# A change to a kernel

A Trainium2 kernel in raw Bass. Each change is traced through the code before it is run; then its result is given, and at the end why.

## The inputs

From the reference program:

~~~python
D_MODEL = 1024
BATCH = 1
SEQ = 256
DEPTH = 2
N_MIXERS = 2
N_A_LAYERS = (DEPTH + 1) // 2
N_B_LAYERS = DEPTH // 2
N_HEADS = 16
HEAD_DIM = 64
N_KV_HEADS = 4
GROUP = N_HEADS // N_KV_HEADS
IDX_HEADS = 8
IDX_DIM = 64
TOPK_MAX = 256
Q_BLOCK = 128
Q_W = N_HEADS * HEAD_DIM
KV_W = N_KV_HEADS * HEAD_DIM
IQ_W = IDX_HEADS * IDX_DIM
DSA_WIDTHS = (Q_W, KV_W, KV_W, IQ_W, IDX_DIM, IDX_HEADS)
DSA_IN = sum(DSA_WIDTHS)
DSA_SPLITS = tuple(int(s) for s in np.cumsum(DSA_WIDTHS)[:-1])
RWKV_HEAD = 64
RWKV_HEADS = D_MODEL // RWKV_HEAD
DECAY_LORA = 64
AAA_LORA = 64
GATE_LORA = 160
GN_EPS = 64e-5
D_FF = 2816
N_MOD = 9
RMS_EPS = 1e-6
kernel_name = "hybrid_dsa_rwkv7_macaron_adaln"
~~~

The reference program's inputs, by name, type and shape:

~~~text
x: float32 [1, 256, 1024]
c: float32 [1, 1024]
ada_w: float32 [2, 1024, 9216]
ada_b: float32 [2, 9216]
ffn_w_gu: float32 [2, 2, 1024, 5632]
ffn_w_down: float32 [2, 2, 2816, 1024]
dsa_w_in: float32 [1, 1024, 2120]
dsa_q_norm: float32 [1, 64]
dsa_k_norm: float32 [1, 64]
dsa_ik_norm: float32 [1, 64]
dsa_w_out: float32 [1, 1024, 1024]
rwkv_mu: float32 [1, 6, 1024]
rwkv_w_rkv: float32 [1, 3, 1024, 1024]
rwkv_w0: float32 [1, 1024]
rwkv_w1: float32 [1, 1024, 64]
rwkv_w2: float32 [1, 64, 1024]
rwkv_a0: float32 [1, 1024]
rwkv_a1: float32 [1, 1024, 64]
rwkv_a2: float32 [1, 64, 1024]
rwkv_g1: float32 [1, 1024, 160]
rwkv_g2: float32 [1, 160, 1024]
rwkv_k_k: float32 [1, 1024]
rwkv_k_a: float32 [1, 1024]
rwkv_r_k: float32 [1, 16, 64]
rwkv_ln_w: float32 [1, 1024]
rwkv_ln_b: float32 [1, 1024]
rwkv_w_out: float32 [1, 1024, 1024]
~~~

## The kernel

This version passes the check below. Parts that the changes do not touch are left out, as marked.

~~~python
from contextlib import ExitStack
import concourse.bass as bass
from concourse import mybir
P = 128
F32 = mybir.dt.float32
F32R = mybir.dt.float32r
BF16 = mybir.dt.bfloat16
ALU = mybir.AluOpType
ACT = mybir.ActivationFunctionType
AX = mybir.AxisListType
RMS_EPS = 1e-6
def trunk(nc, a, out):
    SEQ, D = a["x"].shape[1:]
    TT = SEQ // P
    KD = D // P
    FF = a["ffn_w_down"].shape[2]
    FB = 256
    NB = FF // FB
    HD = 64
    QH = a["dsa_w_out"].shape[1] // HD
    KVH = 4
# ... lines 22 to 33 left out
    HALF = 512
    NMOD = a["ada_w"].shape[2] // D
    HV = NMOD * D // HALF
    assert TT == 2 and KD == 8 and FF == NB * FB and NB == 11
    FFN_BLOCK0 = (0, 18, 29, 48)
    ADA_FRONT = 4
    FRONT = ((2, 0), (0, 2), (3, 1), (1, 3))
    FRONT_PIECES = (4, 2, 2, 4)
    ON_PE = 2
    ADA_FFN = ((4, 10), (17, 10), (27, 9), (36, 0))
    ADA_DSA = 14
    ctx = ExitStack()
    with ctx:
# ... lines 47 to 99 left out
        ada_raw = place("ada_raw", [P, 4, 2, HALF])
        ada_acc = place("ada_acc", [P, HALF])
        ada_bias = place("ada_bias", [P, HALF])
        spare_at = top["at"]
        front = place("front", [P, ADA_FRONT, KD, HALF], at=gu_hi_at)
        front_bias = place("front_bias", [P, ADA_FRONT, HALF], at=ada_at)
# ... lines 106 to 161 left out
        S = place("S", [P, KD, HD], at=r0 + 16384)
# ... lines 163 to 176 left out
        consts = sem("consts")
        c_in = sem("c_in")
# ... lines 179 to 183 left out
        ada_in = [sem(f"ada_in_{i}") for i in range(4)]
        bias_in = sem("bias_in")
        front_in = [[sem(f"front_in_{j}_{i}") for i in range(FRONT_PIECES[j])] for j in range(ADA_FRONT)]
        front_step = sem("front_step")
        ada_step = sem("ada_step")
        ada_sum = sem("ada_sum")
        mods_ready = sem("mods_ready")
# ... lines 191 to 196 left out
        d_done = [sem("d_done_0"), sem("d_done_1")]
# ... lines 198 to 305 left out
        ada_w = a["ada_w"].rearrange("l (k p) n -> l p k n", p=P)
# ... lines 307 to 310 left out
        GROUPS = [(0, "ik", None, 0), (1, "iq", 0, 0), (2, "iq", 1, 0), (3, "q", 0, 0), (6, "q", 0, 4), (7, "k", 0, 0),
# ... lines 312 to 319 left out
        def slice_of(f, b):
            v0 = ADA_FFN[f][0]
            if isinstance(b, int):
                return divmod(v0 + b, HV)
            layer = (v0 + 3) // HV
            return layer, b + (v0 - layer * HV)
        def run_blocks(eng, f, step):
            for first, count, loop in blocks_of(f):
                nv = ADA_FFN[f][1]
                if not loop:
                    for b in range(first, first + count):
                        step(b, b % 2, b < nv)
                else:
                    with eng.Fori(first, first + count - 1, 2) as b:
                        step(b, first % 2, first < nv)
                        step(b + 1, (first + 1) % 2, first < nv)
        def group_norm(eng, t, chained):
# ... lines 337 to 341 left out
            for d in range(2):
                ds = slice(d * HALF, (d + 1) * HALF)
                chained(eng.tensor_tensor(gn_sq[:], y_tok[:, t, ds], y_tok[:, t, ds], ALU.mult))
# ... lines 345 to 347 left out
        def group_scale(eng, t, chained):
# ... lines 349 to 353 left out
            vh = v_tok[:, t, :].rearrange("p (h c) -> p h c", c=HD)
            bonus = rstat[:, t * RH:(t + 1) * RH].unsqueeze(2).broadcast_to([P, RH, HD])
            chained(eng.tensor_tensor(vh, vh, bonus, ALU.mult))
            chained(eng.tensor_tensor(y, y, v_tok[:, t, :], ALU.add))
            for d in range(2):
                ds = slice(d * HALF, (d + 1) * HALF)
                eng.tensor_tensor(y_tok[:, t, ds], y_tok[:, t, ds], g_tok[:, t, ds], ALU.mult).then_inc(m_ready[t], 1)
        block = ctx.enter_context(nc.Block())
        @block.sync
        def _(sp):
            x = a["x"].rearrange("b (t p) d -> p (b t) d", p=P)
            sp.dma_start(ccol[:], a["c"].rearrange("b (k p) -> p (b k)", p=P)).then_inc(c_in, 16)
            sp.wait_ge(consts, 1)
            sp.dma_start(front_bias[0:1, :, :].rearrange("p v n -> p (v n)"), a["ada_b"][0:1, 0:ADA_FRONT * HALF]
                         ).then_inc(c_in, 16)
            def load_front(j):
                hv, slot = FRONT[j]
                n = KD // FRONT_PIECES[j]
                for i in range(FRONT_PIECES[j]):
                    sp.dma_start(front[:, slot, n * i:n * i + n, :],
                                 ada_w[0, :, n * i:n * i + n, hv * HALF:(hv + 1) * HALF]).then_inc(front_in[j][i], 16)
            load_front(0)
            sp.dma_start(h[:], x).then_inc(h_in, 16)
            load_front(1)
            load_front(2)
            def slot_free(n, i, first):
                if not first:
                    sp.wait_ge(split[i], n)
            def load_block(n, i, left, right, first=False):
                slot_free(n, i, first)
                dst = raw[:, i, :].rearrange("p (k g c) -> p k g c", k=4, g=2)
                sp.dma_start(dst[:, :, 0, :], left).then_inc(raw_in[i], 16)
                sp.dma_start(dst[:, :, 1, :], right).then_inc(raw_in[i], 16)
            def load_mixer_block(n, w, cols, buf=raw, free=False):
                width = cols.stop - cols.start
                for i in range(2):
                    slot_free(n, i, free)
                    dst = buf[:, i, 0:4 * width].rearrange("p (k c) -> p k c", k=4)
                    src = w.rearrange("(k p) c -> p k c", p=P)
# ... lines 393 to 398 stand in the diff
                        sp.dma_start(head_gain[e * HD:(e + 1) * HD, i:i + 1], a[name].rearrange("l c -> c l")
# ... lines 400 to 405 stand in the diff
                layer, j = divmod(f, 2)
                n0 = FFN_BLOCK0[f]
                def gate_up(b, n):
                    for i in range(2):
                        if f == 0 and isinstance(b, int) and b == 0 and i == 1:
                            load_front(3)
                        rows = ffn_gu[layer, j, :, 4 * i:4 * i + 4, :, bass.ds(b * FB, FB)]
                        load_block(n, i, rows[:, :, 0, :], rows[:, :, 1, :], isinstance(n, int) and n == 0)
                def step(b, odd, ada):
                    if isinstance(b, int) and b == 0:
                        gate_up(0, n0)
                    gate_up(b + 1, n0 + b + 1)
# ... lines 418 to 423 stand in the diff
                    sp.wait_ge(d_done[1], f * NB)
                sp.dma_start(last_raw[:], ffn_dn[layer, j, :, 2 * NB - 2:2 * NB, :]).then_inc(last_in, 16)
            def rwkv(q):
                for i in range(6):
                    sp.dma_start(mu[:, i, :], a["rwkv_mu"][0, i:i + 1, :].rearrange("o (k p) -> p (o k)", p=P)
                                 ).then_inc(rwkv_in, 16)
                for i, name in enumerate(("rwkv_w0", "rwkv_a0", "rwkv_k_k", "rwkv_k_a")):
                    sp.dma_start(cols[:, i, :], a[name].rearrange("o (k p) -> p (o k)", p=P)).then_inc(rwkv_in, 16)
                r_k = a["rwkv_r_k"].rearrange("o (k e) c -> (o e c) k", e=2)
                sp.dma_start(cols[:, 4, :], r_k).then_inc(rwkv_in, 16)
                load_mixer_block(V_BLOCK, a["rwkv_w_rkv"][0, 2], slice(0, HALF))
                sp.wait_ge(ada_step, (36 - ADA_FRONT) * KD)
                sp.wait_ge(d_done[1], 3 * NB)
                for name, dst in (("rwkv_w1", w1), ("rwkv_a1", a1), ("rwkv_g1", g1)):
                    sp.dma_start(dst[:], a[name][0].rearrange("(k p) n -> p k n", p=P)).then_inc(lora1_in, 16)
                sp.wait_ge(uT_ready, 4)
                sp.dma_start(wa2[0:WA, :], a["rwkv_w2"][0]).then_inc(lora2_in, 16)
                sp.dma_start(wa2[WA:2 * WA, :], a["rwkv_a2"][0]).then_inc(lora2_in, 16)
                sp.dma_start(g2[:, 0, :], a["rwkv_g2"][0, 0:P, :]).then_inc(lora2_in, 16)
                sp.dma_start(g2[0:GL - P, 1, :], a["rwkv_g2"][0, P:GL, :]).then_inc(lora2_in, 16)
                load_mixer_block(V_BLOCK + 1, a["rwkv_w_rkv"][0, 2], slice(HALF, D))
                for j in range(2):
                    for i in range(2):
                        load_mixer_block(R_BLOCK + 2 * j + i, a["rwkv_w_rkv"][0, j], slice(i * HALF, (i + 1) * HALF))
                blocks = [(t, c) for t in range(TT) for c in range(4)]
                def dram_block(i, t, c):
                    rows = slice((4 * t + c) * RH, (4 * t + c + 1) * RH)
                    return inv_dram[i][rows, :].rearrange("h (s u) -> s h u", s=CH)
                def sbuf_block(t, c):
                    return inv[c * CH:(c + 1) * CH, t, :, c * CH:(c + 1) * CH]
                sp.wait_ge(ba_out, 8)
                for t, c in blocks:
                    sp.dma_start(dram_block(0, t, c), sbuf_block(t, c)).then_inc(inv_saved, 16)
                sp.wait_ge(inv_saved, 16 * len(blocks))
                sp.wait_ge(tok_out, 12)
                sp.dma_start(inv_in[:].rearrange("p s u -> p (s u)"), inv_dram[0]).then_inc(inv_loaded, 16)
                sp.wait_ge(inv_made, 1)
                sp.dma_start(inv_dram[1], inv_out[:].rearrange("p s u -> p (s u)")).then_inc(inv_stored, 16)
                sp.wait_ge(inv_stored, 16)
# ... lines 463 to 472 left out
            ffn(0)
            dsa()
            ffn(1)
            ffn(2)
            rwkv(4)
            ffn(3)
            out_rows = out.rearrange("b (t p) d -> p (b t) d", p=P)
            for i in range(4):
                t, d = divmod(i, 2)
                sp.wait_ge(h_ready, 4 * 5 + i + 1)
                sp.dma_start(out_rows[:, t, d * HALF:(d + 1) * HALF], h[:, t, d * HALF:(d + 1) * HALF]
                             ).then_inc(stored, 16)
            sp.wait_ge(stored, 4 * 16)
        @block.gpsimd
        def _(pool):
            nc.gpsimd.memset(front_bias[:], 0.0).then_inc(consts, 1)
            nc.gpsimd.memset(stat[:, 8:9], RMS_EPS).then_inc(consts, 1)
            nc.gpsimd.memset(ident[:], 0.0).then_inc(consts, 1)
            nc.gpsimd.memset(ones[:], 1.0).then_inc(consts, 1)
            nc.gpsimd.memset(ada_bias[:], 0.0).then_inc(consts, 1)
            pool.wait_ge(consts, 5)
            nc.gpsimd.affine_select(out=ident[:], in_=ident[:], compare_op=ALU.not_equal, fill=1.0, base=0,
                                    pattern=[[-1, P]], channel_multiplier=1).then_inc(consts, 1)
            def causal(made, counts, buf, fill, masked):
                for t in range(TT):
                    pool.wait_ge(made, counts[t])
                    own = buf[:, t, t * P:(t + 1) * P]
                    nc.gpsimd.affine_select(out=own, in_=own, compare_op=ALU.is_ge, fill=fill, base=0,
                                            pattern=[[-1, P]], channel_multiplier=1).then_inc(masked, 1)
            nc.gpsimd.memset(masks[:], 1.0).then_inc(masks_made, 1)
            nc.gpsimd.memset(block_ones[:], 1.0).then_inc(masks_made, 1)
            made = {"masks": 2}
            def select(view, base, pattern, multiplier):
                pool.wait_ge(masks_made, made["masks"])
                nc.gpsimd.affine_select(out=view, in_=view, compare_op=ALU.is_ge, fill=0.0, base=base, pattern=pattern,
                                        channel_multiplier=multiplier).then_inc(masks_made, 1)
                made["masks"] += 1
            for i in range(2):
                view = masks[:, i, :].rearrange("p (c u) -> p c u", u=CH)
                select(view, 0, [[-CH, 4], [0, CH]], 1)
                select(view, CH - 1, [[CH, 4], [0, CH]], -1)
                select(view, i - 1, [[CH, 4], [1, CH]], -1)
            view = block_ones[:].rearrange("p (e c) -> p e c", e=2)
            select(view, 0, [[-HD, 2], [0, HD]], 1)
            select(view, HD - 1, [[HD, 2], [0, HD]], -1)
            causal(relu_used, (2, 6), score, NEG, score_masked)
            causal(offset_ready, (1, 2), offset, HIDDEN, offset_masked)
            pool.wait_ge(reads_ready, 1)
            pool.wait_ge(wa_out, 2 * KD)
            for k in range(KD):
                ins = nc.gpsimd.tensor_scalar(gain[:, k, :], aT[:, k, :], cols[:, 3, k:k + 1], cols[:, 5, k:k + 1],
                                              ALU.mult, ALU.add)
            ins.then_inc(gain_ready, 1)
            pool.wait_ge(gain_ready, 1)
            for half in range(2):
                ks = slice(4 * half, 4 * half + 4)
                pool.wait_ge(rc_out, 6 + 2 * half)
                nc.gpsimd.tensor_tensor(kTc[:, ks, :], kTc[:, ks, :], gain[:, ks, :], ALU.mult).then_inc(kt_ready, 1)
                pool.wait_ge(kt_ready, half + 1)
                nc.gpsimd.tensor_tensor(gain[:, ks, :], rT[:, ks, :], kTc[:, ks, :], ALU.mult).then_inc(rk_ready, 1)
            pool.wait_ge(decay_out, 3)
            pool.wait_ge(g_ready[1], RWKV_OUT0)
            nc.gpsimd.tensor_tensor(kdT[:], kTc[:], cum[:], ALU.mult).then_inc(kd_ready, 1)
            for g in range(TT * RH // 4):
                t, h0 = divmod(4 * g, RH)
                pool.wait_ge(pairs_raw, 4 * g + 4)
                for i in range(3):
                    view = pairs[t][:, h0:h0 + 4, i, :]
                    mask = masks[:, i % 2 ^ 1, :].unsqueeze(1).broadcast_to([P, 4, P])
                    ins = nc.gpsimd.tensor_tensor(view, view, mask, ALU.mult)
                ins.then_inc(pairs_out, 1)
            steps = {"gn": 0}
            def chained(ins):
                steps["gn"] += 1
                ins.then_inc(gn_step, 1)
                pool.wait_ge(gn_step, steps["gn"])
            pool.wait_ge(rstd_ready, 1)
            pool.wait_ge(ln_in, 2 * 16)
            pool.wait_ge(bonus_out, 1)
            pool.wait_ge(g_out, 4)
            group_scale(nc.gpsimd, 0, chained)
        @block.tensor
        def _(pe):
            def ada_total(v, spread):
                pe.wait_ge(ada_step, (v - ADA_FRONT) * KD + KD)
                nc.tensor.matmul(spread[:], ones[:], ada_acc[:], start=True, stop=True).then_inc(ada_sum, 1)
            def front_products(j):
                spread = TB[j % 2]
                if j >= 2:
                    pe.wait_ge(mods_ready, j - 1)
# ... lines 563 to 621 left out
            def turn_hidden(ub, half, first=False):
                pe.wait_ge(hid_ready[half], ub + 1)
                if not first:
# ... lines 625 to 628 left out
            def down_last(f, half):
                pe.wait_ge(hT_ready[half], f * NB + NB)
                if half == 0:
                    pe.wait_ge(last_ready, f + 1)
                for d in range(2):
# ... lines 634 to 637 left out
                    mm.then_inc((d_first if d == 0 else d_done)[half], 1)
            def down(f, ub, half, start):
# ... lines 640 to 647 left out
                mm.then_inc(d_done[half], 1)
            def ffn(f, q):
# ... lines 650 to 657 left out
                v0, nv = ADA_FFN[f]
                def step(b, odd, ada):
                    ub, par = f * NB + b, (n0 + odd) % 2
                    peeled = isinstance(b, int)
                    if not (peeled and b == 0):
                        pe.wait_ge(hid_ready[0], ub)
                    if not (peeled and n0 + b == 0):
                        gate_up(n0 + b, par, 0)
                    if not (peeled and b == 0):
                        turn_hidden(ub - 1, 1, peeled and ub == 1)
                        if nv and not (peeled and b > nv):
                            pe.wait_ge(hT_ready[0], ub)
                            ada_total(v0 + b - 1, TB[0])
                        down(f, ub - 1, 0, peeled and b == 1)
                        pe.wait_ge(hid_ready[1], ub)
                    elif f:
                        turn_tile(q, 1)
                        pe.wait_ge(xT_ready, turned + 4)
                    if not (peeled and n0 + b == 0):
                        gate_up(n0 + b, par, 1)
                    if nv and not (peeled and (b == 0 or b > nv)):
                        pe.wait_ge(mods_ready, v0 + b)
                    turn_hidden(ub, 0, peeled and ub == 0)
                    if not (peeled and b == 0):
                        down(f, ub - 1, 1, peeled and b == 1)
                run_blocks(pe, f, step)
                last = f * NB + NB - 1
                n, par = n0 + NB - 1, (n0 + NB - 1) % 2
# ... lines 686 to 688 left out
                if nv == NB - 1:
                    pe.wait_ge(hT_ready[0], last)
                    ada_total(v0 + nv - 1, TB[0])
                down(f, last - 1, 0, False)
                if nv == NB - 1:
                    pe.wait_ge(mods_ready, v0 + nv)
# ... lines 695 to 703 left out
            def dsa(q):
                for i, (_, width, _) in enumerate(DSA_IN):
# ... lines 706 to 714 left out
                    if i in (1, 2, 3):
                        ada_total(ADA_DSA - 1 + i, TB[i % 2])
                def turn_group(g):
                    b, what, t, first = GROUPS[g]
# ... lines 719 to 724 left out
                    else:
# ... lines 726 to 730 left out
                        tiles = [z[:, t, c0 + (first + j) * P:c0 + (first + j + 1) * P] for j in range(4)]
                    if b >= 6:
                        pe.wait_ge(mods_ready, ADA_DSA + 3)
# ... lines 734 to 773 left out
            def attend(hh):
# ... lines 775 to 778 left out
                v0 = V0 + hh // (QH // KVH) * HD
                out_rows = bank[6 + j % 2][e * HD:(e + 1) * HD, :]
                nc.tensor.matmul(out_rows[:, 0:SEQ], z[:, 0, v0:v0 + HD], probsT[:, hh % 2, 0:SEQ],
                                 start=True, stop=False, skip_group_check=True)
                nc.tensor.matmul(out_rows[:, P:SEQ], z[:, 1, v0:v0 + HD], probsT[:, hh % 2, SEQ:SEQ + P],
                                 start=False, stop=True, skip_group_check=True).then_inc(o_ready, 1)
            def rwkv(q):
# ... lines 786 to 808 left out
                for t in range(TT):
                    ts = slice(t * P, (t + 1) * P)
                    for d in range(2):
                        ds = slice(d * HALF, (d + 1) * HALF)
                        nc.tensor.matmul(acc[t][d][:], hid_g[:, 0, ts], g2[:, 0, ds], start=True, stop=False)
                        mm = nc.tensor.matmul(acc[t][d][:], hid_g[0:GL - P, 1, ts], g2[0:GL - P, 1, ds],
# ... lines 815 to 947 left out
                        mm.then_inc(u_mm, 1)
                    if c == 4:
                        pe.wait_ge(ys_out, 2)
                    for e in range(2):
                        hr = slice(e * HD, (e + 1) * HD)
                        for j in range(KD):
                            mm = nc.tensor.matmul(bank[4 + e][rows, j * HD:(j + 1) * HD],
                                                  AR[hr, j, t, 1, cc * CH:(cc + 1) * CH], S[hr, j, :],
                                                  start=True, stop=True, tile_position=(e * HD, cc * CH))
                    mm.then_inc(ys_ready, 1)
                    pe.wait_ge(u_ready, 2 * c + 2)
                    if c < NC - 1:
                        state_update(c, 1, U, bank[2]).then_inc(s_mm, 1)
                    if c < NC - 2:
                        pe.wait_ge(kv_out, c + 1)
                        state_update(c + 1, 2, v_tok, bank[3]).then_inc(kv_mm, 1)
                    if c in (4, 5):
                        outputs(0, range(8 * (c - 4), 8 * (c - 3)))
                pe.wait_ge(y_sum, 2)
                outputs(1, range(RH))
                for i in range(4):
                    t, d = divmod(i, 2)
                    pe.wait_ge(m_ready[t], d + 1)
                    for k in range(4):
                        mm = nc.tensor.transpose(bank[i][:, k * P:(k + 1) * P],
                                                 y_tok[:, t, (4 * d + k) * P:(4 * d + k + 1) * P], ident[:])
                    mm.then_inc(m_turned, 1)
                pe.wait_ge(m_split, 4)
                mixer_out(q, RWKV_OUT0)
            pe.wait_ge(consts, 6)
            pe.wait_ge(c_ready, 2)
            for j in range(3):
                front_products(j)
                front_total(j)
            ffn(0, 0)
            dsa(1)
            ffn(1, 2)
            ffn(2, 3)
            rwkv(4)
# ... lines 987 to 1003 stand in the diff
            def round_block(n, par, first=False, width=HALF, buf=raw, free=False, halves=range(2)):
                if not (first or free):
                    act.wait_ge(g_ready[1], n - 1)
                for i in halves:
                    act.wait_ge(raw_in[i], 32 * n + 32)
                    nc.scalar.copy(gu_hi[:, par, 4 * i:4 * i + 4, 0:width],
                                   buf[:, i, 0:4 * width].rearrange("p (k c) -> p k c", k=4)).then_inc(hi_ready[i], 1)
            def round_last(f):
                act.wait_ge(last_in, 16 * f + 16)
                nc.scalar.copy(last_hi[:], last_raw[:]).then_inc(last_hi_ready, 1)
            def round_down(f, ub, first):
                if not first:
                    act.wait_ge(d_done[1], ub)
                act.wait_ge(raw_in[2], 16 * (ub - f) + 16)
                nc.scalar.copy(dn_hi[:], raw[:, 2, :].rearrange("p (t d) -> p t d", t=2)
                               ).then_inc(hi_ready[2], 1)
            def silu(n, ub, half, first=False):
                act.wait_ge(g_ready[half], n + 1)
                if not first:
                    act.wait_ge(t_ready[half], ub)
                nc.scalar.activation(hid[:, half, :], G[half][:, 0:FB], ACT.Silu).then_inc(silu_done[half], 1)
            def round_hidden(ub, half, first=False):
                act.wait_ge(t_ready[half], ub + 1)
                if not first:
                    act.wait_ge(d_done[half], ub)
                nc.scalar.copy(hT_hi[:, half], TB[half][:, 0:2 * P].rearrange("p (t c) -> p t c", t=2)
                               ).then_inc(hT_hi_ready[half], 1)
            def turned_x(i):
                act.wait_ge(xn_turned, i + 1)
                d, t = divmod(i, 2)
                nc.scalar.copy(xT_hi[:, 4 * d:4 * d + 4, t * P:(t + 1) * P],
                               bank[4 + i][:].rearrange("p (k c) -> p k c", k=4)).then_inc(xT_hi_ready, 1)
            def squares_of_h(q):
                act.wait_ge(h_in, 16)
                for t in range(TT):
                    if q:
                        act.wait_ge(h_ready, 4 * q if t else 4 * q - (1 if q in (2, 5) else 2))
                    if t:
                        act.wait_ge(half_square, t)
                    nc.scalar.activation(junk[:], h[:, t, :], ACT.Square,
                                         accum_out=stat[:, t:t + 1]).then_inc(half_square, 1)
            def root_table():
                nc.scalar.activation(stat[:, 9:10], stat[:, 8:9], ACT.Sqrt)
            def deviation(q, t):
                for d in range(2):
                    act.wait_ge(h_ready, 4 * (q - 1) + 2 * t + d + 1)
                    act.wait_ge(half_square, 4 * q - 2 + 2 * t + d)
                    nc.scalar.activation(junk[:, d * HALF:(d + 1) * HALF], h[:, t, d * HALF:(d + 1) * HALF], ACT.Square,
                                         accum_out=stat[:, 10 + 2 * t + d:11 + 2 * t + d]).then_inc(half_square, 1)
                act.wait_ge(tile_var, 2 * q + t)
                nc.scalar.activation(stat[:, 4 + t:5 + t], stat[:, 2 + t:3 + t], ACT.Sqrt, bias=stat[:, 8:9], scale=1.0 / D
                                     ).then_inc(tile_root, 1)
            def turned_tile(q, t, plain=False):
                for d in range(2):
                    act.wait_ge(xn_turned, 4 * q + 2 * t + d + 1)
                    src = bank[2 * t + d][:].rearrange("p (k c) -> p k c", k=4)
                    part = (slice(None), slice(4 * d, 4 * d + 4), slice(t * P, (t + 1) * P))
                    if plain:
                        nc.scalar.copy(uT[part], src).then_inc(uT_ready, 1)
                    else:
                        nc.scalar.copy(xT_hi[part], src).then_inc(xT_hi_ready, 1)
            def dsa(q):
                def round_in(i):
                    n = DSA_BLOCK0 + i
# ... lines 1068 to 1075 stand in the diff
                        act.wait_ge(g_ready[half], DSA_BLOCK0 + i + 1)
                        nc.scalar.copy(dst(half), G[half][:, 0:width]).then_inc(z_out[half], 1)
                    if i < len(DSA_IN) - 1:
# ... lines 1079 to 1086 stand in the diff
                            r = dstat[:, roots[0]:roots[1]]
                            act.wait_ge(mean_ready, i)
                            nc.scalar.activation(r, r, ACT.Sqrt).then_inc(mean_root, 1)
                act.wait_ge(gains_in, 6 * 16)
                for g, (b, what, t, first) in enumerate(GROUPS):
                    act.wait_ge(group_turned, g + 1)
                    gain = {"q": 0, "k": 1, "ik": 2, "iq": None}[what]
                    src = bank[b][:].rearrange("p (j c) -> p j c", j=4)
                    if what == "ik":
                        dst, src = ikT[:], bank[b][:, 0:SEQ]
                    elif what == "q":
                        dst = qT[:, first:first + 4, t * P:(t + 1) * P]
                    else:
                        dst = (kT if what == "k" else iqT)[:, :, t * P:(t + 1) * P]
                    if gain is None:
                        nc.scalar.copy(dst, src).then_inc(group_out, 1)
                    else:
                        nc.scalar.activation(dst, src, ACT.Copy, scale=head_gain[:, gain:gain + 1]).then_inc(group_out, 1)
                for i, (b, _, _) in enumerate(SCORES):
                    act.wait_ge(scores_ready, i + 1)
                    act.wait_ge(k_normed, TT)
                    if i >= 2:
                        act.wait_ge(relu_used, i - 1)
                    nc.scalar.activation(relu[:, i % 2, :], bank[b][:], ACT.Relu).then_inc(relu_ready, 1)
                for i in range(2 * QH + 1):
                    if i < 2 * QH:
                        t = i % 2
                        act.wait_ge(max_ready, i + 1)
                        nc.scalar.activation(probs[:, i % 4, 0:(t + 1) * P], probs[:, i % 4, 0:(t + 1) * P], ACT.Exp,
                                             bias=dstat[:, 8 + i % 4:9 + i % 4],
                                             accum_out=dstat[:, 12 + i % 4:13 + i % 4]).then_inc(exp_ready, 1)
                    if i >= 4 and i % 2 == 0:
                        turned_probs(i // 2 - 2)
                for hh in range(QH - 1, QH):
                    turned_probs(hh)
                act.wait_ge(oT_out, QH // 2)
                for i in range(2):
                    ks = slice(4 * i, 4 * i + 4)
                    nc.scalar.copy(xT_hi[:, ks, :], oT[i]).then_inc(oT_hi_ready, 1)
# ... lines 1126 to 1220 left out
                    for d in range(2):
                        act.wait_ge(x1_ready, 2 * t + d + 1)
                        nc.scalar.copy(U[:, t, d * HALF:(d + 1) * HALF], bank[b0 + d][:]).then_inc(x1_out, 1)
                for t, (b0, b1) in enumerate(((6, 2), (4, 0))):
                    for d in range(2):
                        act.wait_ge(u0_ready, 2 * t + d + 1)
                        nc.scalar.copy(U0[:, t, d * HALF:(d + 1) * HALF], bank[b0 + d][:]).then_inc(u0_out, 1)
                    for d in range(2):
                        act.wait_ge(wt_ready, 2 * t + d + 1)
                        nc.scalar.copy(WT[:, 4 * d:4 * d + 4, t * P:(t + 1) * P],
                                       bank[b1 + d][:].rearrange("p (k c) -> p k c", k=4)).then_inc(wt_out, 1)
                for t in range(TT):
                    updates_out([(1, 2, 3), (4, 5, 6)][t])
                    act.wait_ge(ys_ready, 4 * t + 4)
                    for e in range(2):
                        nc.scalar.copy(y_tok[:, t, :].rearrange("p (j e c) -> p j e c", e=2, c=HD)[:, :, e, :],
                                       bank[4 + e][:].rearrange("p (j c) -> p j c", c=HD)).then_inc(ys_out, 1)
                round_block(RWKV_OUT0, 0, buf=out_raw, free=True)
                act.wait_ge(gn_var, 1)
                nc.scalar.activation(rstat[:, 64:64 + RH], rstat[:, 32:32 + RH], ACT.Sqrt).then_inc(gn_root, 1)
                act.wait_ge(yg_ready, 4)
                act.wait_ge(gn_var, 2)
                nc.scalar.activation(rstat[:, 64 + RH:64 + 2 * RH], rstat[:, 32 + RH:32 + 2 * RH], ACT.Sqrt
                                     ).then_inc(gn_root, 1)
                round_block(RWKV_OUT0 + 1, 1, free=True)
                for i in range(4):
                    act.wait_ge(m_turned, i + 1)
                    t, d = divmod(i, 2)
                    nc.scalar.copy(xT_hi[:, 4 * d:4 * d + 4, t * P:(t + 1) * P],
                                   bank[i][:].rearrange("p (k c) -> p k c", k=4)).then_inc(m_hi, 1)
                root_table()
                deviation(q + 1, 0)
                turned_tile(q + 1, 0)
            def ffn(f, q):
                n0 = FFN_BLOCK0[f]
                v0, nv = ADA_FFN[f]
                if f in (1, 3):
                    act.wait_ge(g_ready[0], n0)
                    round_block(n0, n0 % 2, free=True)
# ... lines 1260 to 1267 stand in the diff
                    if not (peeled and b == 0):
# ... lines 1269 to 1276 stand in the diff
                        round_hidden(ub - 1, 1, peeled and ub == 1)
                        if nv and not (peeled and b > nv):
                            copy_mods(v0 + b - 1, slice_of(f, b - 1)[1], TB[0])
                run_blocks(act, f, step)
                last, n = f * NB + NB - 1, n0 + NB - 1
                follows = f in (0, 1, 2)
                width = DSA_SMALL if f == 0 else HALF
                silu(n - 1, last - 1, 1)
                round_hidden(last - 1, 0)
                round_down(f, last - 1, False)
                round_last(f)
                if follows:
                    round_block(n + 1, (n + 1) % 2, width=width, halves=range(0, 1))
                silu(n, last, 0)
                round_hidden(last - 1, 1)
                if nv == NB - 1:
                    copy_mods(v0 + nv - 1, slice_of(f, nv - 1)[1], TB[0])
                if follows:
                    round_block(n + 1, (n + 1) % 2, width=width, halves=range(1, 2))
                round_hidden(last, 0)
                if follows:
                    root_table()
                    deviation(q + 1, 0)
                silu(n, last, 1)
                if follows:
                    turned_tile(q + 1, 0, plain=f == 2)
                round_hidden(last, 1)
                if follows:
                    root_table()
            act.wait_ge(c_in, 2 * 16)
            nc.scalar.activation(cact[:], ccol[:], ACT.Silu).then_inc(c_ready, 1)
            nc.scalar.activation(c_wide[:], ccol[:, 0:ON_PE].unsqueeze(2).broadcast_to([P, ON_PE, P]), ACT.Silu
                                 ).then_inc(c_ready, 1)
            act.wait_ge(consts, 6)
            copy_mods(0, FRONT[0][0], TB[0])
            squares_of_h(0)
            act.wait_ge(tile_var, 1)
            nc.scalar.activation(stat[:, 4:6], stat[:, 2:4], ACT.Sqrt).then_inc(tile_root, 1)
            copy_mods(1, FRONT[1][0], TB[1])
# ... lines 1316 to 1323 left out
            ffn(0, 0)
            dsa(1)
            ffn(1, 2)
            ffn(2, 3)
            rwkv(4)
            ffn(3, 5)
        @block.vector
        def _(dve):
            count = {"step": 0, "root": 0}
            def chain(ins):
                count["step"] += 1
                ins.then_inc(dve_step, 1)
                dve.wait_ge(dve_step, count["step"])
            def ada_products(v):
                u = v - ADA_FRONT
                dve.wait_ge(bias_in, 16 * u + 16)
                dve.wait_ge(ada_sum, v)
                for k in range(KD):
                    if k % 2 == 0:
                        dve.wait_ge(ada_in[k // 2], 16 * u + 16)
                    if k:
                        dve.wait_ge(ada_step, u * KD + k)
                    nc.vector.scalar_tensor_tensor(out=ada_acc[:], in0=ada_raw[:, k // 2, k % 2, :],
                                                   scalar=cact[:, k:k + 1], in1=ada_acc[:] if k else ada_bias[:],
                                                   op0=ALU.mult, op1=ALU.add).then_inc(ada_step, 1)
            def front_products(j):
                if j >= 2:
                    dve.wait_ge(ada_sum, j - 1)
                hv, slot = FRONT[j]
                total = front_acc[j % 2]
                for k in range(ON_PE, KD):
# ... lines 1355 to 1358 left out
                    nc.vector.scalar_tensor_tensor(out=total, in0=front[:, slot, k, :], scalar=cact[:, k:k + 1],
                                                   in1=total if k > ON_PE else front_bias[:, hv, :],
# ... lines 1361 to 1375 left out
            def first_modulate():
# ... lines 1377 to 1385 left out
                dve.wait_ge(mods_ready, 2)
# ... lines 1387 to 1392 left out
                dve.wait_ge(mods_ready, 4)
# ... lines 1394 to 1420 left out
            def scaled(q, t, scale):
                for d in range(2):
# ... lines 1423 to 1427 left out
                    count["step"] += 1
# ... lines 1429 to 1443 left out
            def residual(q, t, gate, last):
                for d in range(2):
                    if d:
                        dve.wait_ge(d_done[t], last + 1)
                    else:
                        dve.wait_ge(d_first[t], last // NB + 1)
# ... lines 1450 to 1463 left out
            def rwkv(q):
# ... lines 1465 to 1565 left out
                def outputs_in(t):
                    for d in range(2):
                        ds = slice(d * HALF, (d + 1) * HALF)
                        dve.wait_ge(yg_ready, 2 * t + d + 1)
                        dve.wait_ge(ys_out, 2 * t + 2)
                        nc.vector.tensor_tensor(y_tok[:, t, ds], y_tok[:, t, ds], bank[6 + d][:], ALU.add
# ... lines 1572 to 1628 left out
            def ffn(f, q):
# ... lines 1630 to 1637 left out
                v0, nv = ADA_FFN[f]
                def step(b, odd, ada):
                    ub, n = f * NB + b, n0 + b
                    peeled = isinstance(b, int)
                    if not (peeled and b == 0):
                        times_up(ub - 1, 1)
                        rest_of_hidden(ub - 1, 0)
                        rest_of_down(f, ub - 1)
                    rest_of_block(n + 1, (n0 + odd + 1) % 2)
                    times_up(ub, 0)
                    if not (peeled and b == 0):
                        rest_of_hidden(ub - 1, 1)
                    if ada:
                        ada_products(v0 + b)
                run_blocks(dve, f, step)
                last, n = f * NB + NB - 1, n0 + NB - 1
# ... lines 1654 to 1666 left out
                dve.wait_ge(mods_ready, (14, 27, 36, 36)[f])
# ... lines 1668 to 1693 left out
            def dsa(q):
# ... lines 1695 to 1704 left out
                for i in range(3):
                    rest_in(i + 1)
                    ada_products(ADA_DSA + i)
# ... lines 1708 to 1797 left out
            ffn(0, 0)
            dsa(1)
            ffn(1, 2)
            ffn(2, 3)
            rwkv(4)
            ffn(3, 5)
_INS = ['x', 'c', 'ada_w', 'ada_b', 'ffn_w_gu', 'ffn_w_down', 'dsa_w_in', 'dsa_q_norm', 'dsa_k_norm', 'dsa_ik_norm',
# ... lines 1805 to 1822 left out
~~~

## The check

Each version is built for the chip and then run in the instruction-level simulator with its race detector on. The run must end, and the outputs must be finite and agree with the reference within bounds. A version can fail by a data race, a semaphore race, a deadlock, NaN or inf, wrong values, a read of memory that it has not written, or a refusal by the build. The simulator fills memory that was never written with NaN and refuses most reads of bytes that still belong to an earlier tile. The race detector takes semaphore waits and drains, with what follows from them, as order. Queue order serves between TensorE's matmuls and transposes, except in the row-tile case below; on another engine it does not order a compute instruction's write after an earlier compute instruction's read, whatever the distance. It also counts as data races, when nothing orders them, two engines on one PSUM bank and 32-partition quadrant, reads included; two matmuls from different row tiles of one tiling mode into one bank and quadrant; and two Pool instructions in which different Q7 cores both read or both write the same 16 partitions, the cores being counted from each operand's start partition. A wait on an engine's compute instruction covers its earlier compute instructions. Most reads of SBUF or PSUM bytes last written under another tensor's name are refused, padding included.

## Change 1, to the kernel above

~~~diff
--- before.py
+++ after.py
@@ -393,6 +393,19 @@
                     for j in range(2):
                         sp.dma_start(dst[:, 2 * j:2 * j + 2, :], src[:, 4 * i + 2 * j:4 * i + 2 * j + 2, cols]
                                      ).then_inc(raw_in[i], 16)
+            def load_ada(v, layer, hv, first=False):
+                done = (v - ADA_FRONT) * KD
+                if first:
+                    sp.wait_ge(mods_ready, ADA_FRONT)
+                else:
+                    sp.wait_ge(ada_step, done - KD + 1)
+                sp.dma_start(ada_bias[0:1, :], a["ada_b"][layer:layer + 1, bass.ds(hv * HALF, HALF)]
+                              ).then_inc(bias_in, 16)
+                for i in range(4):
+                    if not first:
+                        sp.wait_ge(ada_step, done + 2 * i - 6)
+                    sp.dma_start(ada_raw[:, i], ada_w[layer, :, 2 * i:2 * i + 2, bass.ds(hv * HALF, HALF)]
+                                  ).then_inc(ada_in[i], 16)
             def dsa():
                 for i, name in enumerate(("dsa_q_norm", "dsa_k_norm", "dsa_ik_norm")):
                     for e in range(2):
@@ -400,6 +413,10 @@
                                      ).then_inc(gains_in, 16)
                 for i, (c0, width, _) in enumerate(DSA_IN):
                     load_mixer_block(DSA_BLOCK0 + i, a["dsa_w_in"][0], slice(c0, c0 + width))
+                    if i == 1:
+                        sp.wait_ge(d_done[1], NB)
+                    if i in (1, 2, 3):
+                        load_ada(ADA_DSA - 1 + i, 0, ADA_DSA - 1 + i)
                 for i in range(2):
                     load_mixer_block(DSA_OUT0 + i, a["dsa_w_out"][0], slice(i * HALF, (i + 1) * HALF))
             def ffn(f):
@@ -418,6 +435,11 @@
                     slot_free(f * (NB - 1) + b, 2, isinstance(b, int) and f * NB + b == 0)
                     sp.dma_start(raw[:, 2, :].rearrange("p (t d) -> p t d", t=2),
                                  ffn_dn[layer, j, :, bass.ds(b * 2, 2), :]).then_inc(raw_in[2], 16)
+                    if f == 2 and isinstance(b, int) and b == 0:
+                        sp.wait_ge(d_done[1], f * NB)
+                    if ada:
+                        load_ada(ADA_FFN[f][0] + b, *slice_of(f, b),
+                                 isinstance(b, int) and ADA_FFN[f][0] + b == ADA_FRONT)
                 run_blocks(sp, f, step)
                 sp.wait_ge(ada_step, (sum(ADA_FFN[f]) - ADA_FRONT) * KD)
                 if f:
@@ -987,17 +1009,6 @@
             ffn(3, 5)
         @block.scalar
         def _(act):
-            def load_ada(v, layer, hv, first=False):
-                done = (v - ADA_FRONT) * KD
-                if not first:
-                    act.wait_ge(ada_step, done - KD + 1)
-                act.dma_start(ada_bias[0:1, :], a["ada_b"][layer:layer + 1, bass.ds(hv * HALF, HALF)]
-                              ).then_inc(bias_in, 16)
-                for i in range(4):
-                    if not first:
-                        act.wait_ge(ada_step, done + 2 * i - 6)
-                    act.dma_start(ada_raw[:, i], ada_w[layer, :, 2 * i:2 * i + 2, bass.ds(hv * HALF, HALF)]
-                                  ).then_inc(ada_in[i], 16)
             def copy_mods(v, hv, spread):
                 act.wait_ge(ada_sum, v + 1)
                 nc.scalar.copy(mods[:, bass.ds(hv, 1), :].rearrange("p a n -> p (a n)"), spread[:]).then_inc(mods_ready, 1)
@@ -1068,8 +1079,6 @@
                     round_block(n, n % 2, width=DSA_IN[i][1] if i < len(DSA_IN) else HALF)
                 deviation(q, 1)
                 turned_tile(q, 1)
-                act.wait_ge(d_done[1], NB)
-                load_ada(ADA_DSA, 0, ADA_DSA)
                 round_in(1)
                 for i, (_, width, dst) in enumerate(DSA_IN):
                     for half in range(TT):
@@ -1079,8 +1088,6 @@
                         round_in(i + 2)
                     if i in (1, 2, 3):
                         copy_mods(ADA_DSA - 1 + i, ADA_DSA - 1 + i, TB[i % 2])
-                    if i in (0, 1):
-                        load_ada(ADA_DSA + 1 + i, 0, ADA_DSA + 1 + i)
                     if i:
                         roots = {1: (0, 2), 2: (16, 16 + 2 * QH), 3: (4, 4 + 2 * KVH)}.get(i)
                         if roots:
@@ -1260,8 +1267,6 @@
                 if f:
                     deviation(q, 1)
                     turned_tile(q, 1)
-                if f == 2:
-                    act.wait_ge(d_done[1], f * NB)
                 def step(b, odd, ada):
                     ub, n = f * NB + b, n0 + b
                     peeled = isinstance(b, int)
@@ -1269,8 +1274,6 @@
                         silu(n - 1, ub - 1, 1, peeled and ub == 1)
                         round_hidden(ub - 1, 0, peeled and ub == 1)
                         round_down(f, ub - 1, peeled and ub == 1)
-                    if ada:
-                        load_ada(v0 + b, *slice_of(f, b), peeled and v0 + b == ADA_FRONT)
                     round_block(n + 1, (n0 + odd + 1) % 2, peeled and n == 0)
                     silu(n, ub, 0, peeled and ub == 0)
                     if not (peeled and b == 0):
~~~

### Trace

1. The hunks in order.
   - SP gains `load_ada`. It touches `ada_bias`, `ada_raw`, `bias_in` and `ada_in[0..3]`, and waits on `mods_ready` or `ada_step`.
   - SP `dsa` gains a wait `d_done[1] >= NB` after block i=1, and loads v=14, 15, 16 at i=1, 2, 3.
   - SP `ffn` `step` gains the `d_done[1]` wait for f=2, b=0, and `load_ada` when `ada`.
   - ACT loses its `load_ada`.
   - ACT `dsa` loses `act.wait_ge(d_done[1], NB)` and the load of v=14, then the loads of v=15 and 16.
   - ACT `ffn` loses the f=2 wait, then the per-step load.

2. First load, f=0, b=0, v=4: done = 0. `ada_raw` shares its start with `front_bias` (`at=ada_at`), which DVE reads in `front_products`. On ACT, program order placed this load; does SP have a substitute? It has `sp.wait_ge(mods_ready, ADA_FRONT)`, value 4. `mods_ready` rises in `copy_mods` after `act.wait_ge(ada_sum, v + 1)`, so the fourth increment follows the fourth total. That total follows all DVE and PE products of the front, the last readers of `front_bias` and `front`. The Pool memset of `ada_bias` is the fifth `consts` step, and PE begins with `pe.wait_ge(consts, 6)`. The partition-0 DMA therefore lands after the memset. Lines 1316 to 1323 and 563 to 621 are left out, so the exact place of the fourth copy is unseen. `first_modulate` nevertheless waits for `mods_ready` 4.

3. Can that wait stop SP for ever? The fourth front slice comes from `load_front(3)`, which SP issues inside `gate_up(0, n0)` at i=1, before the `load_ada` call in the same step. `gate_up(1, 1)` already waits for `split[i] >= 1`, as before. Nothing issued later by SP feeds the four front slices. The wait is reached with its producers supplied.

4. Steady state in f=0, b=1, v=5: done = 8. The bias waits for `ada_step >= 1`, which is product k=0 of v=4, the only reader of `ada_bias`. Slot i waits for 2i+2: 2, 4, 6, 8. Slot i is read by k=2i and 2i+1, whose completion is counts 2i+1 and 2i+2. Each slot is free exactly then. A middle trip, b=5, v=9: done = 40, bias at 33, slots at 34, 36, 38, 40. The last, b=9, v=13: done = 72, slots up to 72, and DVE takes `ada_step` to 80. The end wait `(sum(ADA_FFN[0]) - ADA_FRONT) * KD` is 80 and covers the load before `last_raw`.

5. Is there a cycle now that SP's weight loads queue behind ada waits? SP step b issues block b+1 and down b, then waits for the products of v-1, which DVE makes at the end of its step b-1. DVE step b-1 needs block b (SP step b-1), down b-2 (older) and its own ada load (SP step b-1). It also needs `ada_sum >= v-1`, from PE's `ada_total` in PE step b-1, which needs `hT_ready[0]` from the same DVE step's `rest_of_hidden(..., 0)`, placed before `ada_products`. Everything lies earlier on SP. For b=1: split[2] >= 1 comes from `rest_of_down` in DVE step 1, ahead of its `ada_products(5)`, and that needs down 0, loaded in SP step 0. No edge points forward.

6. Semaphore sharing: two in-flight DMAs on one `bias_in` or `ada_in[i]` would let partial counts meet a wait, as the Trainium skill's DMA page warns. Bias v+1 is issued only after product 0 of v, which followed `bias_in >= 16u+16`. Slot i of v+1 follows product 2i+1, which stands behind the `ada_in[i]` wait at k=2i. One transfer per semaphore is in flight, so the issuing queue does not matter.

7. SP in `dsa`. The order is blocks 11, 12, wait `d_done[1] >= 11`, ada 14, block 13, ada 15, block 14, ada 16, block 15. Does DVE need anything sooner? Its loop is `rest_in(1)` (block 12), products 14, `rest_in(2)` (block 13), products 15, `rest_in(3)` (block 14), products 16. Ada 15: done = 88, slots up to 88, reached by products 14, whose load precedes. Block 14 needs split 14 from `rest_in(2)`, which needs block 13 and stands behind products 14. Ada 16 needs 96 from products 15; those need `ada_sum >= 15`, PE's total at i=1 after block 12. `d_done[1] >= 11` needs `last_raw`, issued at the end of SP `ffn(0)`. The sequences match.

8. `last_raw` and its split copies seem to share the ada area, given the waits; the placements are left out. For v=14 the `d_done[1]` wait of 11 orders PE's reads, and the producers of those copies precede PE. For f=2, v=27 the wait is `d_done[1] >= 22`, before `load_ada`. PE reaches it from data that SP loads before this wait. Both protections moved with the load.

9. The removed ACT waits may have guarded ACT's own later writes. In `dsa(1)`, `deviation(q, 1)` waits for `h_ready` 4, and `residual` raises that for tile 1 after `dve.wait_ge(d_done[t], last + 1)`. ACT is therefore already behind `d_done[1] >= 11` transitively. The same chain with q=3 serves f=2. The `ada_step` waits ACT lost do not guard its copies: `copy_mods` has `ada_sum`, and `round_last` has `last_in`, which SP issues after the ada wait.

10. Ffn(1), b=0, v=17: done = 104, met when `dsa` products end. Could late DSA scratch in the ada area be overwritten early, since ACT used to stand after all its DSA work? SP first passes `gate_up(1, 19)`, needing `split[i] >= 19`, the split of block 18. DVE's place for it is unseen, but splitting needs the rounded half, which ACT makes in `round_block(n0, ...)` after `act.wait_ge(g_ready[0], n0)`, i.e. 18. The attention reads precede that on PE and ACT. The remaining part of the output projection uses operands whose placement is left out; no printed line puts them in the ada area.

11. Indices and legality. `slice_of(1, 0)` gives (0, 17); in a loop `layer` = 1 and hv = b - 1. For f=2 hv = b + 9. `first` short-circuits on a register `b`. SP already runs `run_blocks` with register waits and `bass.ds`. The transfers are float32 DRAM to SBUF copies, which SP may issue. All names are visible in `trunk`: `ada_w`, `slice_of`, `ADA_DSA`, `ADA_FFN`. In f=3, nv=0 gives no load, and the end wait of 256 is met by v=35. `bias_in` reaches 512 through 32 loads, as before.

12. Weighing: no fault is found. The riskiest new access is SP's first write of `ada_raw` over `front_bias`, closed by `sp.wait_ge(mods_ready, ADA_FRONT)`; next is the v=17 load, closed by `split[i] >= 19`. What is left is unseen placement in the ada area. The forecast is that the version passes.

Verdict before the run: it passes the check (chance of passing: 87 in 100).

### Result

The version passed the check. It also gave the right result on a Trainium2 chip.

## Why change 1 passed

A near version failed with a data race:

~~~text
RaceCondition: Single-core race (core 0)
WRITE(ada_raw_76) without proper synchronization with prior op WRITE(front_bias_80) that updates c_in to 32, but this WRITE only waited on c_in >= 0. Both are SDMA packets (numbered per (queue, engine) ring, over the whole run, in the order their producers registered them): prior is packets on HWDGE queue of SP (qSPDynamicHW) engines 0 (#1 on engine 0); current is packets on SWDGE queue 0 (qPoolDynamic) engines 0,1,2,3,4,5,6,7,8,9,10,11,12,13,14,15 (#1 on engine 0): different DMA queues, and nothing but a waited semaphore orders packets across queues. Remedy: wait the earlier DMA's semaphore b [cut]
[cut]
~~~

From that version to this one (the hunks that bear on the fault; one other is left out):

~~~diff
--- before.py
+++ after.py
@@ -394,4 +394,17 @@
                         sp.dma_start(dst[:, 2 * j:2 * j + 2, :], src[:, 4 * i + 2 * j:4 * i + 2 * j + 2, cols]
                                      ).then_inc(raw_in[i], 16)
+            def load_ada(v, layer, hv, first=False):
+                done = (v - ADA_FRONT) * KD
+                if first:
+                    sp.wait_ge(mods_ready, ADA_FRONT)
+                else:
+                    sp.wait_ge(ada_step, done - KD + 1)
+                sp.dma_start(ada_bias[0:1, :], a["ada_b"][layer:layer + 1, bass.ds(hv * HALF, HALF)]
+                              ).then_inc(bias_in, 16)
+                for i in range(4):
+                    if not first:
+                        sp.wait_ge(ada_step, done + 2 * i - 6)
+                    sp.dma_start(ada_raw[:, i], ada_w[layer, :, 2 * i:2 * i + 2, bass.ds(hv * HALF, HALF)]
+                                  ).then_inc(ada_in[i], 16)
             def dsa():
                 for i, name in enumerate(("dsa_q_norm", "dsa_k_norm", "dsa_ik_norm")):
@@ -419,4 +436,9 @@
                     sp.dma_start(raw[:, 2, :].rearrange("p (t d) -> p t d", t=2),
                                  ffn_dn[layer, j, :, bass.ds(b * 2, 2), :]).then_inc(raw_in[2], 16)
+                    if f == 2 and isinstance(b, int) and b == 0:
+                        sp.wait_ge(d_done[1], f * NB)
+                    if ada:
+                        load_ada(ADA_FFN[f][0] + b, *slice_of(f, b),
+                                 isinstance(b, int) and ADA_FFN[f][0] + b == ADA_FRONT)
                 run_blocks(sp, f, step)
                 sp.wait_ge(ada_step, (sum(ADA_FFN[f]) - ADA_FRONT) * KD)
@@ -516,31 +538,6 @@
             select(view, 0, [[-HD, 2], [0, HD]], 1)
             select(view, HD - 1, [[HD, 2], [0, HD]], -1)
-            def load_ada(v, layer, hv, first=False):
-                done = (v - ADA_FRONT) * KD
-                if not first:
-                    pool.wait_ge(ada_step, done - KD + 1)
-                pool.dma_start(ada_bias[0:1, :], a["ada_b"][layer:layer + 1, bass.ds(hv * HALF, HALF)]
-                              ).then_inc(bias_in, 16)
-                for i in range(4):
-                    if not first:
-                        pool.wait_ge(ada_step, done + 2 * i - 6)
-                    pool.dma_start(ada_raw[:, i], ada_w[layer, :, 2 * i:2 * i + 2, bass.ds(hv * HALF, HALF)]
-                                  ).then_inc(ada_in[i], 16)
-            def ffn(f):
-                v0 = ADA_FFN[f][0]
-                if f == 2:
-                    pool.wait_ge(d_done[1], f * NB)
-                def step(b, odd, ada):
-                    if ada:
-                        load_ada(v0 + b, *slice_of(f, b), isinstance(b, int) and v0 + b == ADA_FRONT)
-                run_blocks(pool, f, step)
-            ffn(0)
-            pool.wait_ge(d_done[1], NB)
-            for i in range(3):
-                load_ada(ADA_DSA + i, 0, ADA_DSA + i)
             causal(relu_used, (2, 6), score, NEG, score_masked)
             causal(offset_ready, (1, 2), offset, HIDDEN, offset_masked)
-            ffn(1)
-            ffn(2)
             pool.wait_ge(reads_ready, 1)
             pool.wait_ge(wa_out, 2 * KD)
~~~

The change could most easily have broken at the first `load_ada`. `front_bias` is placed `at=ada_at`, and the message shows `ada_raw` colliding with it. ACT, the old issuer, had already passed `act.wait_ge(c_in, 2 * 16)` and the front `copy_mods` calls. SP has issued the `front_bias` DMA, and issue is not completion.

`sp.wait_ge(mods_ready, ADA_FRONT)` is enough to keep it right. Its fourth increment comes from an ACT copy behind the `c_in` wait, so the earlier DMA has landed. Each copy also follows `act.wait_ge(ada_sum, v + 1)`, so the front totals, and through them likely the reads of `front_bias`, are over.

The near version issued the loads from Pool, and its `load_ada` put every wait under `if not first:`. Its first load therefore waited for nothing that covers the DMA. The message says so: prior `WRITE(front_bias_80)` raises `c_in` to 32, current `WRITE(ada_raw_76)` "only waited on c_in >= 0", on different DMA queues. The rule is in the message, and the Trainium skill's DMA page agrees: only a waited completion semaphore orders two DMAs on different queues.

Later loads are held by `ada_step`. For v=5 the bias waits for 1 and the slots for 2, 4, 6 and 8, each just after its last reader.

The trace in hindsight. The forecast was right. Step 2 decided it: it found the overlay of `front_bias` and the `mods_ready` wait that replaces ACT's program order. It argued from the readers and left out the DMA write that the message names; `act.wait_ge(c_in, 2 * 16)` carries that part.

Recounted: 8, 40 and 72 for v=5, 9 and 13; 88, 96 and 104 for v=15, 16 and 17; the end waits 80 and 256; 32 loads giving 512; `HV` 18.

Steps 2, 8 and 10 rest partly on left-out lines: the fourth front copy, the placement of `last_raw` and its copies, and DSA scratch in the ada area. The pass settles these doubts for the simulator, and the correct chip result is consistent with it. It also bears out the no-cycle argument of steps 3, 5 and 7.

To carry over. When DMA issue moves to another engine, list what the old engine had already waited for before the first transfer, above all where the destination overlays an earlier DMA's buffer. Check that the new issuer waits on a semaphore that implies the earlier DMA's completion and its last reader.
